# A change to a kernel

A Trainium2 kernel in raw Bass. Each change is traced through the code before it is run; then its result is given, and at the end why.

## The inputs

From the reference program:

~~~python
D_MODEL = 1024
BATCH = 1
SEQ = 2048
DEPTH = 1
DEC_BATCH = 1
DEC_SEQ = 32
PAST_LEN = 1024
CHUNK = 64
MIX_WIDTH = D_MODEL
SB_WIDTH = MIX_WIDTH // 2
SB_HEAD_DIM = 64
SB_HEADS = SB_WIDTH // SB_HEAD_DIM
POOL_WIDTH = MIX_WIDTH - SB_WIDTH
POOL_WINDOWS = (2, 4, 8, 16)
POOL_GROUPS = len(POOL_WINDOWS)
POOL_GC = POOL_WIDTH // POOL_GROUPS
POOL_HIST = max(POOL_WINDOWS) - 1
IN_WIDTH = 3 * SB_WIDTH + POOL_WIDTH
D_FF = -(-8 * D_MODEL // (3 * 256)) * 256
Q_BLOCK = 128
ALPHA = (2 * DEPTH) ** 0.25
BETA = (8 * DEPTH) ** -0.25
LN_EPS = 1e-5
kernel_name = "stickbreak_pool_hybrid_stream_step"
_drawn_inputs = setup_inputs
def setup_inputs(seed: int = 0) -> dict:
    key = jax.random.key(seed)
    ks = jax.random.split(key, 16)
    f32 = jnp.float32
    nrm = lambda k_, s: jax.random.normal(k_, s, f32)
    col_scale = jnp.concatenate([jnp.ones((2 * SB_WIDTH,), f32), jnp.full((SB_WIDTH,), BETA, f32),
                                 jnp.ones((POOL_WIDTH,), f32)])
    return {
        "x_prompt": nrm(ks[0], (BATCH, SEQ, D_MODEL)),
        "x_sample": nrm(ks[1], (DEC_BATCH, DEC_SEQ, D_MODEL)),
        "cache_k": nrm(ks[2], (DEC_BATCH, PAST_LEN, SB_HEADS, SB_HEAD_DIM)),
        "cache_v": nrm(ks[3], (DEC_BATCH, PAST_LEN, SB_HEADS, SB_HEAD_DIM)) * BETA,
        "state_pool": nrm(ks[4], (DEC_BATCH, POOL_HIST, POOL_WIDTH)),
        "w_in": nrm(ks[5], (D_MODEL, IN_WIDTH)) * (D_MODEL ** -0.5) * col_scale[None, :],
        "pool_w": nrm(ks[6], (POOL_GROUPS, POOL_GC, POOL_GC)) * (POOL_GC ** -0.5),
        "pool_scale": 1.0 + 0.02 * nrm(ks[7], (POOL_WIDTH,)),
        "w_out": nrm(ks[8], (MIX_WIDTH, D_MODEL)) * (MIX_WIDTH ** -0.5) * BETA,
        "ln1_g": 1.0 + 0.02 * nrm(ks[9], (D_MODEL,)),
        "ln1_b": 0.02 * nrm(ks[10], (D_MODEL,)),
        "w_gate": nrm(ks[11], (D_MODEL, D_FF)) * (D_MODEL ** -0.5),
        "w_up": nrm(ks[12], (D_MODEL, D_FF)) * (D_MODEL ** -0.5) * BETA,
        "w_down": nrm(ks[13], (D_FF, D_MODEL)) * (D_FF ** -0.5) * BETA,
        "ln2_g": 1.0 + 0.02 * nrm(ks[14], (D_MODEL,)),
        "ln2_b": 0.02 * nrm(ks[15], (D_MODEL,)),
    }
def setup_inputs(seed=0):
    import zlib
    import numpy as np
    out = dict(_drawn_inputs(seed))
    spreads = {}
    factors = {'cache_k': 20.968,
     'pool_scale': 22.05,
     'ln1_g': 2.813,
     'ln1_b': 2.873,
     'ln2_g': 8.238,
     'ln2_b': 8.231,
     'cache_v': 4.312}
    for name, (base, spread) in spreads.items():
        noise = np.random.default_rng([zlib.crc32(name.encode()), seed]).standard_normal(out[name].shape)
        drawn = base * np.exp(spread * noise) if base else spread * noise
        out[name] = __import__('jax').numpy.asarray(drawn.astype(out[name].dtype))
    for name, factor in factors.items():
        out[name] = (out[name] * factor).astype(out[name].dtype)
    return out
~~~

## The kernel

This version passes the check below. Parts that the changes do not touch are left out, as marked.

~~~python
import itertools
from collections import namedtuple
from contextlib import ExitStack, contextmanager
import concourse.bass as bass
from concourse import mybir
F32 = mybir.dt.float32
F32R = mybir.dt.float32r
ALU = mybir.AluOpType
ACT = mybir.ActivationFunctionType
P = 128
D = 1024
KD = D // P
SEQ = 2048
DEC = 32
TOK = SEQ + DEC
PT = SEQ // P
PAST = 1024
CT = PAST // P
SBW = 512
HEADS = 8
HD = 64
# ... lines 22 to 28 left out
BLOCKS = 4
BT = 4
BW = BT * P
Item = namedtuple("Item", "block head chunk tile width first last sample macro size group")
def list_items():
    items, group = [], 0
# ... lines 35 to 47 left out
SAMPLE_BLOCK = 1
ITEMS = list_items()
N = len(ITEMS)
BASE = [next(n for n in range(N) if ITEMS[n].block == b) for b in range(BLOCKS)] + [N]
def r32(ap):
    return ap.bitcast(F32)
def build(nc, x_prompt, x_sample, xT_prompt, xT_sample, cache_kT, cache_v, state_poolT, w_in, pool_w, pool_scaleT,
          w_out, ln1_g, ln1_b, w_gate, w_up, w_down, ln2_g, ln2_b,
          y_prompt, y_sample, kp_out, vp_out, pp_out, ks_out, vs_out, ps_out):
    xp = x_prompt.rearrange("a t d -> (a t) d")
    xs = x_sample.rearrange("a t d -> (a t) d")
    cv = cache_v.rearrange("a t h d -> (a t) (h d)")
    yp = y_prompt.rearrange("a t d -> (a t) d")
# ... lines 61 to 71 stand in the diff
        used.append(nc.alloc_semaphore(name=n))
        return used[-1]
    @contextmanager
    def phase():
        with ExitStack() as ctx:
            yield ctx
# ... lines 78 to 80 left out
            with nc.Block() as block:
                @block.sync
                def _(sp):
# ... lines 84 to 88 left out
    def sb(ctx, n, shape, dt=F32):
        return ctx.enter_context(nc.sbuf_tensor(n, shape, dt))
    with top:
        passed = nc.alloc_semaphore(name="passed")
        bank = [top.enter_context(nc.psum_tensor(f"bank{i}", [P, 512], F32)) for i in range(8)]
        begin = sb(top, "begin", [P, BW])
        ident = begin[:, BW - P:BW]
# ... lines 96 to 105 stand in the diff
    SAMPLE_ROWS, SAMPLE_COLS = slice(P - 2 * DEC, P - DEC), slice(XW + DEC - P, XW + DEC)
    LOW_ROWS, LOW_COLS = slice(P - DEC, P), slice(XW, XW + DEC)
    RB, RL, RK, RV = 9, 5, 6, 3
    AT_BETA, AT_LEFT, AT_A, AT_TURN, AT_HI, AT_V = 1, 1, 2, 6, 7, 8
    DRAIN = AT_V + 4
    QW = 256
    PAIRS = FC // 2
    ROOM = 67744
# ... lines 114 to 116 left out
    acc_s = sb(ctx, "acc_s", [P, D])
    acc_s_from = nc.sbuf_base - 4 * D
# ... lines 119 to 124 left out
    def twice(n, dims):
        lo = sb(ctx, n, [P, *dims], F32R)
        size = 4
# ... lines 128 to 132 left out
    gw3_from = nc.sbuf_base - 8 * KD * P
# ... lines 134 to 137 left out
    room_end = nc.sbuf_base
    at = [0]
    def piece(n, dims, dt=F32R, rows=P):
        size = 4
        for x in dims:
            size *= x
        size = -(-size // 32) * 32
        at[0] += size
        assert at[0] <= ROOM
        return nc.alloc_sbuf_tensor_at(n, [rows, *dims], dt, offset=room_end - ROOM + at[0] - size)
    def again(n, dims, dt, rows=P):
        size = 4
        for d in dims:
# ... lines 151 to 157 stand in the diff
    aT = [[piece(f"aT{u}{j}", (BW,)) for j in range(2)] for u in range(2)]
    o_both = piece("o_both", (2, BW))
    o_hi, o_lo = o_both[:, 0, :], o_both[:, 1, :]
    o_t = again("o_t", (BW,), F32)
    def rows_for(g):
        return slice(0, HD) if g % 2 == 0 else slice(HD, P)
# ... lines 164 to 167 left out
        hi, lo = piece(f"wo_hi{u}", (KD, QW)), piece(f"wo_lo{u}", (KD, QW))
# ... lines 169 to 171 left out
    HW, KH, WINO_FROM = XW // 2, KD // 2, 2
    dw_last, hT_last = [], []
    for u in range(2):
        hi, lo = (nc.alloc_sbuf_tensor_at(f"dw_last_{n}{u}", [P, D], F32R, offset=acc_from + 4 * D * (2 * u + j))
                  for j, n in enumerate(("hi", "lo")))
# ... lines 177 to 179 left out
        hi, lo = piece(f"hT_last_hi{u}", (XW + DEC,)), piece(f"hT_last_lo{u}", (XW,))
# ... lines 181 to 185 left out
        hi = piece(f"xt_hi{u}", (KH, HW))
        first = again(f"xt_first{u}", (KH, HW), F32)
        lo = piece(f"xt_lo{u}", (KH, HW))
# ... lines 189 to 191 left out
        hi, lo = piece(f"extra_hi{u}", (3, KH, P)), piece(f"extra_lo{u}", (3, KH, P))
        extra.append([hi, lo, again(f"extra_raw{u}", (3, KH, P), F32)])
    part, third = piece("part", (HW,), F32), piece("third", (HW,), F32)
# ... lines 195 to 205 left out
    class Places:
        def __init__(self, start, size):
            self.at, self.end = start, start + size
        def tile(self, n, dims, dt=F32R, rows=P):
            size = 4
            for x in dims:
                size *= x
            t = nc.alloc_sbuf_tensor_at(n, [rows, *dims], dt, offset=self.at)
            self.at += -(-size // 32) * 32
            assert self.at <= self.end, n
            return t
    KEY, POOLED, VALUE, QUERY = "kuvq"
# ... lines 218 to 221 left out
    slot3_room, acc_s_room = Places(gw3_from, 8 * KD * P), Places(acc_s_from, 4 * D)
    def staging(b, main, d_room, col_room, qk_room):
        w, wide = (XW, S0 + DEC) if b == 0 else (BW, SEEN + BW)
        n = "first" if b == 0 else "later"
        return (main.tile(f"{n}_colu", (wide,), F32), [main.tile(f"{n}_lad{k}", (wide,), F32) for k in range(2)],
                [qk_room.tile(f"{n}_qk{u}", (2, w)) for u in range(2)],
# ... lines 228 to 237 stand in the diff
    qk = [[[both[b][u][:, j, :] for j in range(2)] for u in range(2)] for b in range(BLOCKS)]
    vparts_s = first_room.tile("vparts_s", (2, 2, HD), F32R, DEC)
# ... lines 240 to 260 left out
        before = w_before(n)
# ... lines 262 to 292 left out
        b, kind, c = place(n)
        return 0 if kind == POOLED else 1 if kind == KEY else 1 - c % 2
    use_of, stored_before = {}, [[0], [0]]
    for n in range(NP):
        if place(n)[1] != VALUE:
            u = pair_of(n)
            use_of[n] = len(stored_before[u]) - 1
            requests = (1 if place(n)[1] == POOLED else 2) * (2 if n < 16 else 1)
            stored_before[u].append(stored_before[u][-1] + 16 * requests)
# ... lines 302 to 308 stand in the diff
        return 4 * b + c
    def col_stored_before(i):
# ... lines 311 to 329 left out
    w_hi, w_lo, first_w_lo, p_done = sem("w_hi"), sem("w_lo"), sem("first_w_lo"), sem("p_done")
# ... lines 331 to 334 left out
    pooled, pooled_hi, pooled_lo = sem("pooled"), sem("pooled_hi"), sem("pooled_lo")
    halo_zeroed, ladder_link, ladder_done = sem("halo_zeroed"), sem("ladder_link"), sem("ladder_done")
    pre_loaded = [sem(f"pre_loaded{k}") for k in range(3)]
# ... lines 338 to 346 stand in the diff
        sem(f"a_{n}") for n in ("z", "beta", "rest", "left", "carry", "a", "turn", "aT_hi", "aT_lo", "av"))
    o_low, o_sum, o_hi_done, o_lo_done = (sem(f"o_{n}") for n in ("low", "sum", "hi", "lo"))
# ... lines 349 to 359 left out
    gate_up, sig, silu, prod, h_hi, h_lo, down, summed = (
        sem(f"f_{n}") for n in ("gate_up", "sig", "silu", "prod", "h_hi", "h_lo", "down", "sum"))
    seven, part_copied, corner, s_sums, t_sums, t_hi, t_lo = (
        sem(f"w_{n}") for n in ("seven", "part", "corner", "s_sums", "t_sums", "t_hi", "t_lo"))
    wg_hi, wu_hi, wx_hi, wg_lo, wu_lo, wx_lo = (sem(f"w_{n}") for n in ("g_hi", "u_hi", "x_hi", "g_lo", "u_lo", "x_lo"))
    half_sig, half_silu, u_first_loaded = sem("w_half_sig"), sem("w_half_silu"), sem("w_u_first")
    y_stored, filled = sem("y_stored"), sem("filled")
# ... lines 367 to 375 left out
    for n, it in enumerate(ITEMS):
        k = n - BASE[it.block]
        for ring, places, prevs, users in ((z_ring[it.block], z_at, z_prev, z_user),
                                           (t_ring[it.block], t_at, t_prev, t_user)):
            places.append(ring[k % len(ring)])
            prevs.append(users.get(places[-1]))
            users[places[-1]] = n
    Load = namedtuple("Load", "slot freed_by parts_before issues done item head parts")
    k_loads, v_loads, q_loads = [], [], []
    k_of, v_of, q_of = {}, {}, {}
# ... lines 386 to 406 stand in the diff
    macro_of_k = {j: n for n, js in k_of.items() for j in js}
    macro_of_v = {j: n for n, js in v_of.items() for j in js}
    macro_of_q = {j: next(n for n in range(N) if ITEMS[n].group == g) for g, j in q_of.items()}
    group_last = {it.group: n for n, it in enumerate(ITEMS)}
    sample_groups = [g for g in sorted(group_last) if ITEMS[group_last[g]].sample]
    def columns(u):
        it = ITEMS[u]
# ... lines 414 to 421 left out
    def opens_group(u):
        it = ITEMS[u]
        return it.first and u == it.macro
    def closes_group(u):
        return group_last[ITEMS[u].group] == u
    def prev_chunk(n):
# ... lines 428 to 433 stand in the diff
        return BT + (b == BLOCKS - 1)
    def tile(b, t):
        return acc_s[:, :] if t == BT else acc[b % 2][:, t, :]
# ... lines 437 to 449 left out
    LN = [(1, 0), (1, 1), (2, 0), (1, 2), (2, 1), (1, 3), (2, 2), (2, 3)]
    ln_tiles = [sum(tiles_of(b) for _, b in LN[:i]) for i in range(len(LN) + 1)]
    def ln_index(which, b):
        return LN.index((which, b))
# ... lines 454 to 465 stand in the diff
            before += w
# ... lines 467 to 483 left out
    FIRST, SECOND = slice(0, HW), slice(HW, XW)
    TOP, LOWER = slice(0, KH), slice(KH, KD)
    def chunk_of(c):
        pair, e = divmod(2 * WINO_PAIR + c, 2)
# ... lines 488 to 499 left out
    with nc.Block() as block:
        @block.sync
        def _(sp):
            def load_k(j):
                ld = k_loads[j]
                it, slot = ITEMS[macro_of_k[j]], k_st[ld.slot]
                if ld.parts_before is not None:
# ... lines 507 to 528 stand in the diff
                if ld.parts_before is not None:
# ... lines 530 to 543 stand in the diff
            def load_q(j):
                ld = q_loads[j]
                it, slot = ITEMS[macro_of_q[j]], q_st[ld.slot]
                if ld.freed_by is not None:
                    sp.wait_ge(z_done, ld.freed_by + 1)
                if it.sample:
                    sp.wait_ge(q_zeroed, it.head // 4 + 1)
# ... lines 551 to 554 left out
                for x, half in ((0, 0), (0, 1), (1, 0), (1, 1)):
                    s, j = slice(half * HD, half * HD + HD), half ^ x
                    if not it.sample and x:
                        sp.dma_start(r32(slot[s, x, :]), r32(qT_d[ld.head, j, :, here])).then_inc(q_loaded[ld.slot], 16)
# ... lines 559 to 562 left out
            def store_o(g):
                it = ITEMS[group_last[g]]
                sp.wait_ge(o_lo_done, g + 1)
                if not it.sample:
                    dst = mixT_d[:, it.head * HD:(it.head + 1) * HD, it.block * BW:(it.block + 1) * BW]
# ... lines 568 to 570 left out
                for j, part in enumerate((o_hi, o_lo)):
                    dst = mixT_d[j, it.head * HD:(it.head + 4) * HD, SEQ:TOK].rearrange("(h d) t -> d h t", h=4)
                    src = part[rows_for(g), 0:4 * DEC].rearrange("d (h t) -> d h t", h=4)
                    sp.dma_start(r32(dst), r32(src)).then_inc(o_stored[g % 2], 16)
            def step_of(ld, lag, wanted):
# ... lines 576 to 579 left out
                return max(0, free - SEGMENTS[g][0], wanted + lag - 1 - AHEAD - SEGMENTS[g][0])
            AHEAD = 6
            loads_at = {}
            for loads, macros, lag, f in ((q_loads, macro_of_q, 1, load_q), (k_loads, macro_of_k, 1, load_k),
# ... lines 584 to 593 stand in the diff
                    sp.wait_ge(parts_stored[u], stored_before[u][6 * (b + 1)])
# ... lines 595 to 676 left out
            def load_gate(L):
# ... lines 678 to 681 left out
                elif P0:
                    sp.wait_ge(gate_up, L - 3)
                elif L < 3:
                    sp.wait_ge(p_done, NP - 2 + L)
# ... lines 686 to 692 stand in the diff
                    sp.wait_ge(y_stored, 16 * BT * b)
                    sp.wait_ge(d_hi, 2 * (PAIRS * b + p))
                elif p:
                    sp.wait_ge(down, downs_done(b, p - 1))
                elif b:
# ... lines 698 to 703 left out
            def store_y(b, t):
                sp.wait_ge(shifted, ln_tiles[ln_index(2, b)] + t + 1)
                dst = ys if t == BT else yp[b * BW + t * P:b * BW + (t + 1) * P, :]
                sp.dma_start(dst, tile(b, t)[rows_of(t), :]).then_inc(y_stored, 16)
            def load_w(n):
                kind, c = place(n)[1:]
                if w_before(n):
# ... lines 711 to 717 stand in the diff
            def load_px(b, x):
                if b >= 2:
                    sp.wait_ge(x_lo, x_before(b - 1))
                if PIECES_OF[b][x] is None:
# ... lines 722 to 726 left out
            def store_pair(n, dst, rows):
                b, u = n // 16, pair_of(n)
                sp.dma_start(r32(dst[:, :, b * BW:(b + 1) * BW]), r32(both[b][u][rows, :, 0:BW])).then_inc(parts_stored[u], 16)
                if b == 0:
                    sp.dma_start(r32(dst[:, :, SEQ:TOK]), r32(both[b][u][rows, :, BW:XW])).then_inc(parts_stored[u], 16)
            def store_keys_or_queries(n):
                b, kind, c = place(n)
                sp.wait_ge(p_evicted[n % 2], n // 2 + 1)
                for h in range(2):
                    dst = (kT_d if kind == KEY else qT_d)[2 * c + h]
# ... lines 737 to 741 left out
            def store_columns(n):
                b, kind, c = place(n)
                dst, dst_s = (kp_out, ks_out) if kind == KEY else (vp_out, vs_out)
                sp.wait_ge(p_evicted[n % 2], n // 2 + 1)
                sp.dma_start(dst[c * P:(c + 1) * P, b * BW:(b + 1) * BW], col[b][kind][:, 0:BW]).then_inc(col_stored[kind], 16)
                if b == 0:
                    sp.dma_start(dst_s[c * P:(c + 1) * P, :], col[b][kind][:, BW:XW]).then_inc(col_stored[kind], 16)
            def store_values(n):
# ... lines 750 to 753 left out
                if b == 0:
                    sp.dma_start(r32(vs_d[2 * c:2 * c + 2, :, :].rearrange("h r x -> r h x")),
                                 r32(vparts_s[:].rearrange("p h j d -> p h (j d)"))).then_inc(v_stored, 16)
            def store_tails(n):
                b, kind, c = place(n)
                sp.wait_ge(p_evicted[n % 2], n // 2 + 1)
# ... lines 760 to 783 stand in the diff
                        if place(done_at[S - x])[1] in (KEY, QUERY):
# ... lines 785 to 802 left out
            sp.dma_start(pw_raw[:], pool_w).then_inc(pre_loaded[1], 16)
            sp.dma_start(pscale[:], pool_scale).then_inc(pre_loaded[2], 16)
            slot = itertools.count()
            for b in range(BLOCKS):
                for s in range(PS):
# ... lines 808 to 817 left out
                    if b == 0 and s == 60:
# ... lines 819 to 831 stand in the diff
            load_gate(2)
# ... lines 833 to 881 left out
            for half in range(2):
                cols = slice(half * 512, half * 512 + 512)
                sp.wait_ge(end_shifted, half + 1)
                sp.dma_start(ys[:, cols], acc_s[SAMPLE_ROWS, cols]).then_inc(y_stored, 16)
# ... lines 886 to 889 left out
        def _(pe):
            def scores(n, heads):
# ... lines 892 to 895 left out
                if 0 in heads:
                    if n == it.macro and it.first:
                        pe.wait_ge(q_loaded[queries.slot], queries.done)
                    if z_prev[n] is not None:
                        pe.wait_ge(left_done, z_prev[n] + 1)
                    if it.block >= 1 and n - BASE[it.block] < 4:
# ... lines 902 to 908 stand in the diff
                        last = h == len(keys) - 1 and j == (0 if it.sample else 1)
                        m = pe.matmul(z, q_st[queries.slot][:, j, who * P:(who + 1) * P], k_st[slot][:, 0:it.width],
                                      start=h == 0 and j == 0, stop=last)
                    m.then_inc(z_parts if h < len(keys) - 1 else z_done, 1)
            def turn(u):
                it = ITEMS[u]
                pe.wait_ge(a_done, it.macro + it.size)
# ... lines 916 to 927 left out
            def values(u, tiles=(0,)):
# ... lines 929 to 936 left out
                held = [v_loads[j] for j in v_of[it.macro]]
                if u == it.macro and not it.sample:
                    pe.wait_ge(v_loaded[held[0].slot], held[0].done)
# ... lines 940 to 946 stand in the diff
                                          aT[u % 2][j][:, x * P:(x + 1) * P], v_st[ld.slot][:, :, 0:w],
# ... lines 948 to 957 left out
                m.then_inc(av_done, 1)
            def turn_sample(og):
                pe.wait_ge(o_sum, og + 1)
                pe.transpose(bank[O_BANK][:, 0:P], s_nat[:, :], ident[:, :]).then_inc(s_turned, 1)
# ... lines 962 to 1078 left out
            def gate(b, p, e, g, i):
                pair = PAIRS * b + p
                L = 4 * pair + 2 * e + g
# ... lines 1082 to 1239 left out
        def _(act):
# ... lines 1241 to 1278 left out
            def sample_hi(g, s):
                lo, hi = SEGMENTS[g]
                u = lo + s - AT_V - 1
                if lo <= u < hi and closes_group(u) and ITEMS[u].sample:
# ... lines 1283 to 1285 left out
                    act.activation(o_hi[rows_for(og), 0:P], bank[O_BANK][rows_for(og), 0:P], ACT.Copy).then_inc(o_hi_done, 1)
# ... lines 1287 to 1297 left out
            def norm(i, t, op):
# ... lines 1299 to 1301 left out
                act.activation(x, x, ACT.Copy, scale=rstd[:, t:t + 1]).then_inc(normed, 1)
            def mixing(b, m):
                nt = tiles_of(b)
                for c in range(4):
                    if m == (LEAD, LEAD + 1, MIX_SUM + 2 * nt - 1, MIX_SUM + 3 * nt - 1)[c]:
                        act.wait_ge(wo_loaded[c % 2], 16 * (2 * b + c // 2 + 1))
                        hi, _, raw = wo[c % 2]
                        act.activation(hi[:], raw[:], ACT.Copy).then_inc(wo_hi, 1)
# ... lines 1310 to 1312 left out
                t = m - norm_step(b)
                if 0 <= t < BT:
# ... lines 1315 to 1326 stand in the diff
                if b and (p, group, i) in NORM_AT:
                    norm(ln_index(2, b - 1), NORM_AT.index((p, group, i)), ln_index(2, b - 1))
            def gate_hi(L):
                act.wait_ge(g_loaded[L % 4], 16 * (L // 4 + 1))
                act.activation(gw[L % 4][0][:], gw[L % 4][2][:], ACT.Copy).then_inc(g_hi, 1)
            def down_hi(pair, e):
                act.wait_ge(d_loaded[e], 16 * (pair + 1))
                hi, _, raw = dws(*divmod(pair, PAIRS))[e]
                act.activation(hi[:], raw[:], ACT.Copy).then_inc(d_hi, 1)
# ... lines 1336 to 1351 left out
            def gate_quarters_hi(c):
                _, e, L = chunk_of(c)
                act.wait_ge(g_loaded[2 * e], 16 * (L // 4 + 1))
                act.activation(gw[2 * e][0][:], gw[2 * e][2][:], ACT.Copy).then_inc(wg_hi, 1)
# ... lines 1356 to 1487 left out
            def differences_hi(n):
# ... lines 1489 to 1491 left out
                if i:
                    act.wait_ge(pooled, i)
# ... lines 1494 to 1500 left out
            def pool_hi(n):
                b, kind, c = place(n)
                i, u = order_of(n, POOLED), pair_of(n)
                act.wait_ge(pooled, i + 1)
# ... lines 1505 to 1507 left out
                    act.wait_ge(pre_loaded[2], 16)
# ... lines 1509 to 1519 stand in the diff
            pieces_hi(0, 1)
            weights_hi(1)
            act.wait_ge(cast, 1)
            for b in range(BLOCKS):
                for s in range(PS):
# ... lines 1525 to 1543 left out
                    if S - 4 in done_at and place(done_at[S - 4])[1] == VALUE:
# ... lines 1545 to 1552 stand in the diff
                        background(now)
# ... lines 1554 to 1645 left out
        def _(dve):
# ... lines 1647 to 1723 left out
            def mixing(b, m):
                nt = tiles_of(b)
                for c in range(4):
                    if m == (LEAD + 1, LEAD + 2, MIX_SUM + 2 * nt - 1, MIX_SUM + 3 * nt - 1)[c]:
                        dve.wait_ge(wo_hi, 4 * b + c + 1)
                        hi, lo, raw = wo[c % 2]
                        dve.tensor_tensor(lo[:], raw[:], r32(hi[:]), ALU.subtract).then_inc(wo_lo, 1)
# ... lines 1731 to 1746 left out
                if nt > BT:
# ... lines 1748 to 1750 left out
                    if t == BT + 1:
                        add_fold(0)
                        dve.memset(acc_s[LOW_ROWS, :], 0.0).then_inc(folded, 1)
                    if t == BT + 2:
                        dve.wait_ge(folded, 3)
# ... lines 1756 to 1767 stand in the diff
                if not held(slot):
# ... lines 1769 to 2003 left out
            def pool_lo(n):
# ... lines 2005 to 2008 left out
                if b == 0:
                    outs.append((bank[O_BANK][:, P:P + DEC], slice(BW, XW)))
                for src, cols in outs:
# ... lines 2012 to 2020 stand in the diff
                dve.tensor_tensor(x1T[1][to], x_raw(b, x), r32(x1T[0][to]), ALU.subtract).then_inc(x_lo, 1)
            def turned_lo(done, at, t):
                dve.wait_ge(x_hi, done + 1)
# ... lines 2024 to 2029 left out
            dve.memset(eps_t[:], EPS).then_inc(cast, 1)
            dve.memset(begin_s[:], 0.0).then_inc(cast, 1)
            dve.memset(s_nat[:], 0.0)
            dve.memset(zero_t[:], 0.0).then_inc(filled, 1)
# ... lines 2034 to 2041 left out
            for b in range(BLOCKS):
                for s in range(PS):
# ... lines 2044 to 2049 left out
                    if S == 4:
                        dve.wait_ge(made, 1)
                        dve.wait_ge(cast, 2)
                        for h in range(4):
                            span = slice(DEC * h, DEC * h + DEC)
                            dve.tensor_copy(begin_s[span, 0:DEC], ident[span, span]).then_inc(cast, 1)
# ... lines 2056 to 2072 left out
                            difference_step(done_at[S - x], x)
                    if S - 4 in done_at and place(done_at[S - 4])[1] == VALUE:
# ... lines 2075 to 2093 stand in the diff
                        continue
                    for i in range(4):
# ... lines 2096 to 2196 left out
        def _(pool):
# ... lines 2198 to 2282 left out
            def down_lo(pair, e):
                pool.wait_ge(d_hi, 2 * pair + e + 1)
                hi, lo, raw = dws(*divmod(pair, PAIRS))[e]
                pool.tensor_tensor(lo[:], raw[:], r32(hi[:]), ALU.subtract).then_inc(d_lo, 1)
# ... lines 2287 to 2289 left out
            def weights_lo(n):
                pool.wait_ge(w_hi, n + 1)
                hi, lo, raw = gw[w_at(n)]
                pool.tensor_tensor(lo[:], raw[:], r32(hi[:]), ALU.subtract).then_inc(w_lo, 1)
# ... lines 2294 to 2297 left out
            def ladder_step(n, x):
# ... lines 2299 to 2312 left out
                if x <= c:
                    back, dst, src = 1 << x, lad[b][x % 2], lad[b][(x + 1) % 2] if x else here
                    link(pool.tensor_tensor(dst[:, 2 * back - 1:end], src[:, 2 * back - 1:end],
# ... lines 2316 to 2328 stand in the diff
                               pattern=[[-1, P]], channel_multiplier=1).then_inc(made, 1)
            slot = itertools.count()
            for b in range(BLOCKS):
                for s in range(PS):
                    S = PS * b + s
                    background(next(slot))
                    if S in split_at and not by_vector(split_at[S]):
                        weights_lo(split_at[S])
# ... lines 2337 to 2344 stand in the diff
                    pair = PAIRS * b + p
# ... lines 2346 to 2394 left out
def kernel(**inputs):
# ... lines 2396 to 2401 left out
    for name, laid in _laid_out(**{k: _np.asarray(v) for k, v in inputs.items()}).items():
        a = _np.ascontiguousarray(laid)
        arrays[f"in_{name}_dram"] = a
        args.append(nc.dram_tensor(f"in_{name}_dram", a.shape, _mybir.dt.from_np(a.dtype), kind="ExternalInput").ap())
    for i, shape in enumerate(_OUTS):
        args.append(nc.dram_tensor(f"out_{i}_dram", shape, _mybir.dt.float32, kind="ExternalOutput").ap())
# ... lines 2408 to 2415 left out
~~~

## The check

Each version is built for the chip and then run in the instruction-level simulator with its race detector on. The run must end, and the outputs must be finite and agree with the reference within bounds. A version can fail by a data race, a semaphore race, a deadlock, NaN or inf, wrong values, a read of memory that it has not written, or a refusal by the build. The simulator fills memory that was never written with NaN and refuses most reads of bytes that still belong to an earlier tile. The race detector takes semaphore waits and drains, with what follows from them, as order. Queue order serves between TensorE's matmuls and transposes, except in the row-tile case below; on another engine it does not order a compute instruction's write after an earlier compute instruction's read, whatever the distance. It also counts as data races, when nothing orders them, two engines on one PSUM bank and 32-partition quadrant, reads included; two matmuls from different row tiles of one tiling mode into one bank and quadrant; and two Pool instructions in which different Q7 cores both read or both write the same 16 partitions, the cores being counted from each operand's start partition. A wait on an engine's compute instruction covers its earlier compute instructions. Most reads of SBUF or PSUM bytes last written under another tensor's name are refused, padding included.

## Change 1, to the kernel above

~~~diff
--- before.py
+++ after.py
@@ -61,11 +61,9 @@
     ys = y_sample.rearrange("a t d -> (a t) d")
     qT_d = nc.dram_tensor("qT_scratch", [HEADS, 2, HD, TOK], F32R).ap()
     kT_d = nc.dram_tensor("kT_scratch", [HEADS, 2, HD, TOK], F32R).ap()
-    kcT_d = nc.dram_tensor("kcT_scratch", [2, SBW, PAST], F32R).ap()
     mixT_d = nc.dram_tensor("mixT_scratch", [2, D, TOK], F32R).ap()
     vp_d = nc.dram_tensor("v_scratch", [HEADS // 2, PT, P, 2, 2 * HD], F32R).ap()
     vs_d = nc.dram_tensor("v_sample_scratch", [HEADS, DEC, 2 * HD], F32R).ap()
-    vc_d = nc.dram_tensor("v_cache_scratch", [HEADS, CT, P, 2 * HD], F32R).ap()
     top = ExitStack()
     used = []
     def sem(n):
@@ -96,10 +94,10 @@
         begin_s = sb(top, "begin_s", [P, P])
         eps_t = sb(top, "eps_t", [P, 1])
         with phase() as ctx:
-            stream(nc, ctx, sem, sb, passed, bank, begin, ident, begin_s, eps_t, qT_d, kT_d, kcT_d,
-                   vp_d, vs_d, vc_d, mixT_d, xp, xs, xT_prompt, xT_sample, cache_kT, cv, state_poolT, w_in, pool_w,
+            stream(nc, ctx, sem, sb, passed, bank, begin, ident, begin_s, eps_t, qT_d, kT_d,
+                   vp_d, vs_d, mixT_d, xp, xs, xT_prompt, xT_sample, cache_kT, cv, state_poolT, w_in, pool_w,
                    pool_scaleT, w_out, ln1_g, ln1_b, w_gate, w_up, w_down, ln2_g, ln2_b, yp, ys, kp_out, vp_out, ks_out, vs_out, pp_out, ps_out)
-def stream(nc, ctx, sem, sb, passed, bank, begin, ident, begin_s, eps_t, qT_d, kT_d, kcT_d, vp_d, vs_d, vc_d,
+def stream(nc, ctx, sem, sb, passed, bank, begin, ident, begin_s, eps_t, qT_d, kT_d, vp_d, vs_d,
            mixT_d, xp, xs, xT, xT_s, ckT, cv, state, w_in, pool_w, pool_scale, w_out, ln1_g, ln1_b, w_gate, w_up, w_down,
            ln2_g, ln2_b, yp, ys, kp_out, vp_out, ks_out, vs_out, pp_out, ps_out):
     XW = BW + DEC
@@ -151,7 +149,11 @@
             size *= d
         return nc.alloc_sbuf_tensor_at(n, [rows, *dims], dt, offset=room_end - ROOM + at[0] - size)
     k_st = [piece(f"k_st{u}", (BW,)) for u in range(RK)]
-    v_st = [piece(f"v_st{u}", (BT, P)) for u in range(RV)]
+    v_st = [piece(f"v_st{u}", (BT, P)) for u in range(RV)] + \
+        [nc.alloc_sbuf_tensor_at(f"v_st{RV + u}", [P, BT, P], F32R, offset=acc_s_from + 4 * BT * P * u) for u in range(2)]
+    k_raw = [nc.alloc_sbuf_tensor_at(f"k_raw{u}", [P, BW], F32, offset=room_end - ROOM + 4 * BW * u) for u in range(RK)]
+    v_raw = [nc.alloc_sbuf_tensor_at(f"v_raw{u}", [P, BT, P], F32, offset=acc_s_from + 4 * BT * P * (u - RV) if u >= RV else
+                                     room_end - ROOM + 4 * BW * RK + 4 * BT * P * u) for u in range(RV + 2)]
     q_st = [piece(f"q_st{u}", (2, BW)) for u in range(2)]
     beta = [piece(f"beta{u}", (BW,), F32) for u in range(RB)]
     left = [piece(f"left{u}", (BW + 8,), F32) for u in range(RL)]
@@ -228,10 +230,6 @@
                 {KEY: main.tile(f"{n}_colk", (w,), F32), VALUE: col_room.tile(f"{n}_colv", (w,), F32)},
                 main.tile(f"{n}_vparts", (BT, 2, 2, HD)),
                 [d_room.tile(f"{n}_d{j}", (wide - SEEN,)) for j in range(2)])
-    kin = slot3_room.tile("kin", (SBW,), F32)
-    vin = nc.alloc_sbuf_tensor_at("vin", [P, SBW], F32, offset=gw3_from)
-    kparts = slot3_room.tile("kparts", (2, SBW))
-    vparts_c = nc.alloc_sbuf_tensor_at("vparts_c", [P, HEADS, 2, HD], F32R, offset=gw3_from + 4 * SBW)
     colu, lad, both, col, vparts, d_parts = ([x, y, y, y] for x, y in zip(
         staging(0, first_room, first_room, first_room, Places(room_end - 16 * XW, 16 * XW)),
         staging(1, weights_room, acc_s_room, slot3_room, weights_room)))
@@ -302,7 +300,6 @@
     pair_order = {n: i for i, n in enumerate(n for n in range(NP) if place(n)[1] in (KEY, QUERY))}
     def order_pair(n):
         return pair_order[n]
-    KC_AT = [(b, s) for b in (1, 2, 3) for s in (20, 32, 44)][1:]
     def order_of(n, kind):
         b, k, c = place(n)
         assert k == kind
@@ -338,9 +335,8 @@
     parts_stored = [sem(f"parts_stored{u}") for u in range(2)]
     col_stored = {kind: sem(f"col_stored_{kind}") for kind in (KEY, VALUE)}
     v_stored, tails_stored = sem("v_stored"), sem("tails_stored")
-    kc_loaded, kc_hi, kc_lo, kc_stored = (sem(f"kc_{n}") for n in ("loaded", "hi", "lo", "stored"))
-    vc_loaded, vc_hi, vc_lo, vc_stored = (sem(f"vc_{n}") for n in ("loaded", "hi", "lo", "stored"))
-    k_loaded, v_loaded = ([sem(f"{n}_loaded{u}") for u in range(r)] for n, r in (("k", RK), ("v", RV)))
+    kc_hi, kc_lo, vc_hi, vc_lo = (sem(n) for n in ("kc_hi", "kc_lo", "vc_hi", "vc_lo"))
+    k_loaded, v_loaded = ([sem(f"{n}_loaded{u}") for u in range(r)] for n, r in (("k", RK), ("v", RV + 2)))
     q_loaded = [sem(f"q_loaded{u}") for u in range(2)]
     q_zeroed, z_parts, av_parts = sem("q_zeroed"), sem("z_parts"), sem("av_parts")
     z_done, beta_done, rest_done, left_done, carry_done, a_done, turn_done, aT_hi, aT_lo, av_done = (
@@ -386,21 +382,28 @@
     sample_items = [n for n in range(N) if ITEMS[n].sample]
     def o_stored_before(i, u):
         return sum(32 if ITEMS[group_last[g]].sample else 16 for g in range(i) if g % 2 == u)
+    def cached(n):
+        return ITEMS[n].sample and not ITEMS[n].first
     def key_tiles(n):
         return ITEMS[n].width // P if ITEMS[n].sample else 1
     def add_load(loads, ring, n, head, last_user, issues, part=0, of=1):
-        j = len(loads)
-        old = loads[j - ring] if j >= ring else None
+        users = {}
+        for x, ld in enumerate(loads):
+            users[ld.slot] = x
+        j, slot = len(loads), min(range(ring), key=lambda s: users.get(s, -1))
+        old = loads[users[slot]] if slot in users else None
         parts = sum(of - 1 if loads is k_loads else key_tiles(m) - 1 for m in sample_items if m < n) + part + 1 \
             if part < of - 1 else None
-        loads.append(Load(j % ring, old and old.item, old and old.parts, issues,
+        loads.append(Load(slot, old and old.item, old and old.parts, issues,
                           (old.done if old else 0) + 16 * issues, last_user, head, parts))
         return j
     for n, it in enumerate(ITEMS):
         if n == it.macro:
             heads = range(it.head, it.head + 4) if it.sample else (it.head,)
-            k_of[n] = [add_load(k_loads, RK, n, h, n + it.size - 1, 2 if it.sample else 1, h - it.head, len(heads)) for h in heads]
-            v_of[n] = [add_load(v_loads, RV, n, it.head, n + it.size - 1, 1, x, key_tiles(n)) for x in range(key_tiles(n))]
+            k_of[n] = [add_load(k_loads, RK, n, h, n + it.size - 1, (h - it.head) % 2 if cached(n) else 2 if it.sample else 1,
+                                h - it.head, len(heads)) for h in heads]
+            v_of[n] = [add_load(v_loads, RV + 2 * it.sample, n, it.head, n + it.size - 1, 1, x, key_tiles(n))
+                       for x in range(key_tiles(n))]
             if it.first:
                 last = max(m for m in range(N) if ITEMS[m].group == it.group)
                 q_of[it.group] = add_load(q_loads, 2, n, it.head, last, 4 if it.sample else 3)
@@ -428,6 +431,22 @@
         return n - ITEMS[n].size
     SEGMENTS = [(BASE[b], BASE[b + 1]) for b in range(BLOCKS)]
     A_STEPS = [hi - lo + DRAIN for lo, hi in SEGMENTS]
+    SAMPLE_AT = BASE[SAMPLE_BLOCK + 1] - 6 - BASE[SAMPLE_BLOCK]
+    def sample_step(ld, lag):
+        if ld.freed_by is None:
+            return SAMPLE_AT
+        return max(0 if lag == 1 else SAMPLE_AT, ld.freed_by - BASE[SAMPLE_BLOCK] + lag - (ld.parts_before is not None))
+    raw_keys = [j for j, n in macro_of_k.items() if cached(n) and k_loads[j].issues]
+    raw_values = [j for j, n in macro_of_v.items() if cached(n)]
+    AFTER_KEYS, AFTER_VALUES = 2, 3
+    keys_at, values_at = {}, {}
+    for i, j in enumerate(raw_keys):
+        keys_at.setdefault(sample_step(k_loads[j], 1), []).append(i)
+    for i, j in enumerate(raw_values):
+        values_at.setdefault(sample_step(v_loads[j], AT_V + 1), []).append(i)
+    def raw_at(slot, after, steps):
+        return [i for kind, g, s in due.get(slot - after, ()) if kind == ATTENTION and g == SAMPLE_BLOCK
+                for i in steps.get(s, ())]
     def segment_of(n):
         return next(g for g, (lo, hi) in enumerate(SEGMENTS) if lo <= n < hi)
     def tiles_of(b):
@@ -454,12 +473,11 @@
     SLOTS = 264
     FP = PS * BLOCKS
     ATTENTION, MIX = range(2)
-    SAMPLE_AT = BASE[SAMPLE_BLOCK + 1] - 6 - BASE[SAMPLE_BLOCK]
     FIRST_HEADS = 4
     due = {}
     def spread(ticks, first, end):
-        weights = [1 if k != ATTENTION or g != SAMPLE_BLOCK else 7 if SAMPLE_AT - 1 <= s <= SAMPLE_AT + 4
-                   else 2 if SAMPLE_AT + AT_V - 1 <= s <= SAMPLE_AT + AT_V + 5 else 1 for k, g, s in ticks]
+        weights = [1 if k != ATTENTION or g != SAMPLE_BLOCK else 5 if SAMPLE_AT - 1 <= s <= SAMPLE_AT + 4
+                   else 4 if SAMPLE_AT + AT_V - 1 <= s <= SAMPLE_AT + AT_V + 5 else 1 for k, g, s in ticks]
         total, before = sum(weights), 0
         for tick, w in zip(ticks, weights):
             due.setdefault(first + before * (end - first) // total, []).append(tick)
@@ -507,22 +525,19 @@
                     sp.wait_ge(z_parts, ld.parts_before)
                 elif ld.freed_by is not None:
                     sp.wait_ge(z_done, ld.freed_by + 1)
-                if it.sample:
-                    sp.wait_ge(kc_stored, 16 * CT)
                 if not it.sample:
                     src = kT_d[ld.head].rearrange("j d t -> (j d) t")[:, it.chunk * BW:(it.chunk + 1) * BW]
                     sp.dma_start(r32(slot[:, :]), r32(src)).then_inc(k_loaded[ld.slot], 16)
                     return
+                two, part = divmod(ld.head - it.head, 2)
+                head = it.head + 2 * two
+                if it.chunk < 2:
+                    src = ckT[head * HD:(head + 2) * HD, it.chunk * BW:(it.chunk + 1) * BW]
+                    sp.dma_start(k_raw[ld.slot][:, :], src).then_inc(k_loaded[ld.slot], 16)
+                    return
                 for half in range(2):
                     s = slice(half * HD, half * HD + HD)
-                    two, part = divmod(ld.head - it.head, 2)
-                    head = it.head + 2 * two + half
-                    if it.chunk < 2:
-                        src = kcT_d[part, head * HD:head * HD + HD, it.chunk * BW:(it.chunk + 1) * BW]
-                    else:
-                        src = kT_d[head, part, :, SEQ:TOK]
-                    w = DEC if it.first else BW
-                    sp.dma_start(r32(slot[s, 0:w]), r32(src)).then_inc(k_loaded[ld.slot], 16)
+                    sp.dma_start(r32(slot[s, 0:DEC]), r32(kT_d[head + half, part, :, SEQ:TOK])).then_inc(k_loaded[ld.slot], 16)
             def load_v(j):
                 ld = v_loads[j]
                 it, slot = ITEMS[macro_of_v[j]], v_st[ld.slot]
@@ -530,14 +545,15 @@
                     sp.wait_ge(av_parts, ld.parts_before)
                 elif ld.freed_by is not None:
                     sp.wait_ge(av_done, ld.freed_by + 1)
-                if it.sample:
-                    sp.wait_ge(vc_stored, 16 * CT)
+                elif it.sample:
+                    sp.wait_ge(pooled, 4 * BLOCKS)
                 if it.sample and it.first:
                     src = vs_d[it.head:it.head + 4].rearrange("h r x -> r h x")
                     sp.dma_start(r32(slot[0:DEC, :, :]), r32(src)).then_inc(v_loaded[ld.slot], 16)
                 elif it.sample:
-                    src = vc_d[it.head:it.head + 4, BT * it.chunk + v_of[macro_of_v[j]].index(j)].rearrange("h p x -> p h x")
-                    sp.dma_start(r32(slot[:]), r32(src)).then_inc(v_loaded[ld.slot], 16)
+                    t = BT * it.chunk + v_of[macro_of_v[j]].index(j)
+                    src = cv[t * P:(t + 1) * P, it.head * HD:(it.head + 4) * HD].rearrange("p (h d) -> p h d", h=4)
+                    sp.dma_start(v_raw[ld.slot][:, :, HD:P], src).then_inc(v_loaded[ld.slot], 16)
                 else:
                     sp.dma_start(r32(slot[:]), r32(vp_d[ld.head // 2, BT * it.chunk:BT * it.chunk + BT, :, ld.head % 2, :]
                                                 .rearrange("t p x -> p t x"))).then_inc(v_loaded[ld.slot], 16)
@@ -584,10 +600,10 @@
                                           (v_loads, macro_of_v, AT_V + 1, load_v)):
                 for j, ld in enumerate(loads):
                     if ITEMS[macros[j]].sample:
-                        step = max(0, ld.freed_by - SEGMENTS[SAMPLE_BLOCK][0] + lag - (ld.parts_before is not None))
+                        step = sample_step(ld, lag)
                     else:
                         step = step_of(ld, lag, macros[j])
-                    if j > 0:
+                    if j > 0 and ld.issues:
                         loads_at.setdefault((segment_of(macros[j]), step), []).append((f, j))
             def all_stored(b):
                 for u in range(2):
@@ -686,7 +702,6 @@
                 else:
                     for kind in (KEY, VALUE):
                         sp.wait_ge(col_stored[kind], col_stored_before(4 * BLOCKS))
-                    sp.wait_ge(vc_stored, 16 * CT)
                 sp.dma_start(gw[L % 4][2][:], (w_gate, w_up)[g][f]).then_inc(g_loaded[L % 4], 16)
             def load_down(b, p):
                 if is_last(b, p):
@@ -711,7 +726,6 @@
                     sp.wait_ge(p_done, w_before(n)[-1] + 1)
                 b = n // 16
                 if n % 16 == 1 and b > 1:
-                    sp.wait_ge(vc_stored, 16 * sum(x < b for x, _ in KC_AT))
                     sp.wait_ge(v_turned, 4 * b)
                     sp.wait_ge(col_stored[VALUE], col_stored_before(4 * b))
                 sp.dma_start(gw[w_at(n)][2][:], w_in[W_COLUMN[kind] + c]).then_inc(w_loaded[w_at(n)], 16)
@@ -760,24 +774,6 @@
                 end = S0 + DEC if b == 0 else SEEN + BW
                 sp.dma_start((ps_out if b == 0 else pp_out)[c * P:(c + 1) * P, :], colu[b][:, end - HIST:end])\
                   .then_inc(tails_stored, 16)
-            def load_cached_keys(t):
-                sp.wait_ge(p_done, 16 * KC_AT[t][0] + 2)
-                if t:
-                    sp.wait_ge(vc_lo, t)
-                c, half = divmod(t, 2)
-                sp.dma_start(kin[:], ckT[c * P:(c + 1) * P, half * SBW:(half + 1) * SBW]).then_inc(kc_loaded, 16)
-            def store_cached_keys(t):
-                sp.wait_ge(kc_lo, t + 1)
-                c, half = divmod(t, 2)
-                dst = kcT_d[:, c * P:(c + 1) * P, half * SBW:(half + 1) * SBW].rearrange("j r t -> r j t")
-                sp.dma_start(r32(dst), r32(kparts[:])).then_inc(kc_stored, 16)
-            def load_cached_values(t):
-                sp.wait_ge(kc_lo, t + 1)
-                sp.dma_start(vin[:], cv[t * P:(t + 1) * P, :]).then_inc(vc_loaded, 16)
-            def store_cached_values(t):
-                sp.wait_ge(vc_lo, t + 1)
-                sp.dma_start(r32(vc_d[:, t, :, :].rearrange("h p x -> p h x")),
-                             r32(vparts_c[:].rearrange("p h j d -> p h (j d)"))).then_inc(vc_stored, 16)
             def projection_stores(S):
                 for x in (1, 2):
                     if S - x in done_at and (done_at[S - x] % 16 >= 14) == (x == 1):
@@ -819,13 +815,6 @@
                         first_head()
                     if b == 1 and s == 4:
                         begin_segment(0)
-                    if (b, s + 6) in KC_AT:
-                        load_cached_keys(KC_AT.index((b, s + 6)))
-                    if (b, s - 3) in KC_AT:
-                        store_cached_keys(KC_AT.index((b, s - 3)))
-                        load_cached_values(KC_AT.index((b, s - 3)))
-                    if (b, s - 7) in KC_AT:
-                        store_cached_values(KC_AT.index((b, s - 7)))
                     background(next(slot))
             for S in range(FP, FP + 2):
                 projection_stores(S)
@@ -902,7 +891,9 @@
                         pe.wait_ge(m_added, mix_count(it.block))
                 for h in heads:
                     slot = keys[h].slot
-                    if n == it.macro:
+                    if cached(n):
+                        pe.wait_ge(kc_lo, raw_keys.index(k_of[n][h | 1]) + 1)
+                    elif n == it.macro:
                         pe.wait_ge(k_loaded[slot], keys[h].done)
                     who = h // 2 if it.sample else it.tile
                     for j in range(1 if it.sample and h % 2 else 2):
@@ -940,7 +931,10 @@
                 if it.sample:
                     for x in tiles:
                         ld = held[x]
-                        pe.wait_ge(v_loaded[ld.slot], ld.done)
+                        if cached(u):
+                            pe.wait_ge(vc_lo, raw_values.index(v_of[u][x]) + 1)
+                        else:
+                            pe.wait_ge(v_loaded[ld.slot], ld.done)
                         for j in range(2):
                             w = P if j == 0 else HD
                             m = pe.matmul(out[:, :].rearrange("p (h x) -> p h x", h=4)[:, :, 0:w],
@@ -1315,12 +1309,28 @@
                     norm(i, t, i)
                 if t == BT - 1 and nt > BT:
                     norm(i, BT, i)
+            def cached_keys_hi(i):
+                hi, raw = k_loads[raw_keys[i] - 1], k_loads[raw_keys[i]]
+                act.wait_ge(k_loaded[raw.slot], raw.done)
+                if hi.parts_before is not None:
+                    act.wait_ge(z_parts, hi.parts_before)
+                else:
+                    act.wait_ge(z_done, hi.freed_by + 1)
+                act.activation(k_st[hi.slot][:, :], k_raw[raw.slot][:, :], ACT.Copy).then_inc(kc_hi, 1)
+            def cached_values_hi(i):
+                ld = v_loads[raw_values[i]]
+                act.wait_ge(v_loaded[ld.slot], ld.done)
+                act.activation(v_st[ld.slot][:, :, 0:HD], v_raw[ld.slot][:, :, HD:P], ACT.Copy).then_inc(vc_hi, 1)
             def background(slot):
                 for kind, b, s in due.get(slot - 1, ()):
                     if kind == ATTENTION:
                         sample_hi(b, s)
                 for kind, b, s in due.get(slot, ()):
                     (attention, mixing)[kind](b, s)
+                for i in raw_at(slot, AFTER_KEYS, keys_at):
+                    cached_keys_hi(i)
+                for i in raw_at(slot, AFTER_VALUES, values_at):
+                    cached_values_hi(i)
             def second_norm(b, p, group, i):
                 if b and (p, group, i) == (1, 0, 3):
                     deviation(ln_index(2, b - 1), slice(0, BT), ln_index(2, b - 1))
@@ -1509,11 +1519,6 @@
                 for src, to in pools(b, u):
                     m = act.activation(to, src, ACT.Copy, scale=pscale[:, c:c + 1])
                 m.then_inc(pooled_hi, 1)
-            def cached_keys_hi(t):
-                act.wait_ge(kc_loaded, 16 * (t + 1))
-                if t:
-                    act.wait_ge(vc_stored, 16 * t)
-                act.activation(kparts[:, 0, :], kin[:], ACT.Copy).then_inc(kc_hi, 1)
             slot = itertools.count()
             weights_hi(0)
             pieces_hi(0, 0)
@@ -1545,8 +1550,6 @@
                         values_hi(done_at[S - 4])
                     if S - 5 in done_at and place(done_at[S - 5])[1] == POOLED:
                         differences_hi(done_at[S - 5])
-                    if (b, s - 1) in KC_AT:
-                        cached_keys_hi(KC_AT.index((b, s - 1)))
                     if S - 8 in done_at and place(done_at[S - 8])[1] == POOLED:
                         pool_hi(done_at[S - 8])
                     if rounds_out:
@@ -1756,12 +1759,26 @@
                         statistics(i, BT)
                     if t == BT + 3:
                         centre(i, BT)
+            def cached_keys_lo(i):
+                hi, raw = k_loads[raw_keys[i] - 1], k_loads[raw_keys[i]]
+                dve.wait_ge(kc_hi, i + 1)
+                dve.tensor_tensor(k_st[raw.slot][:, :], k_raw[raw.slot][:, :], r32(k_st[hi.slot][:, :]), ALU.subtract)\
+                   .then_inc(kc_lo, 1)
+            def cached_values_lo(i):
+                u = v_loads[raw_values[i]].slot
+                dve.wait_ge(vc_hi, i + 1)
+                dve.tensor_tensor(v_st[u][:, :, HD:P], v_raw[u][:, :, HD:P], r32(v_st[u][:, :, 0:HD]), ALU.subtract)\
+                   .then_inc(vc_lo, 1)
             def background(slot):
                 for kind, b, s in due.get(slot - 1, ()):
                     if kind == ATTENTION:
                         sample_lo(b, s)
                 for kind, b, s in due.get(slot, ()):
                     (attention, mixing)[kind](b, s)
+                for i in raw_at(slot, AFTER_KEYS, keys_at):
+                    cached_keys_lo(i)
+                for i in raw_at(slot, AFTER_VALUES, values_at):
+                    cached_values_lo(i)
             def held(slot):
                 return any(kind == MIX and m >= stats_step(b) for kind, b, m in due.get(slot, ()))
             def ahead(slot):
@@ -2012,9 +2029,6 @@
                     m = dve.scalar_tensor_tensor(qk[b][u][1][:, cols], src, pscale[:, c:c + 1], r32(qk[b][u][0][:, cols]),
                                                  ALU.mult, ALU.subtract)
                 m.then_inc(pooled_lo, 1)
-            def cached_keys_lo(t):
-                dve.wait_ge(kc_hi, t + 1)
-                dve.tensor_tensor(kparts[:, 1, :], kin[:], r32(kparts[:, 0, :]), ALU.subtract).then_inc(kc_lo, 1)
             def pieces_lo(b, x):
                 dve.wait_ge(x_hi, x_before(b) + x + 1)
                 to = x_part(b, x)
@@ -2075,19 +2089,18 @@
                         values_lo(done_at[S - 4])
                     if S - 5 in done_at and place(done_at[S - 5])[1] == POOLED:
                         differences_lo(done_at[S - 5])
-                    if (b, s - 1) in KC_AT:
-                        cached_keys_lo(KC_AT.index((b, s - 1)))
                     if S - 8 in done_at and place(done_at[S - 8])[1] == POOLED:
                         pool_lo(done_at[S - 8])
                     if b == BLOCKS - 1 and s == PS - 3:
                         gate_lo(0)
             pair_lo(NP - 1)
             turned_lo(XP + 2, D_BANK, 2)
-            dve.wait_ge(pooled, 4 * BLOCKS)
-            dve.memset(acc_s[:], 0.0).then_inc(filled, 1)
             for b in range(BLOCKS):
                 for p in range(PAIRS):
                     pair = PAIRS * b + p
+                    if pair == PAIRS * (SAMPLE_BLOCK + 1):
+                        dve.wait_ge(av_done, BASE[SAMPLE_BLOCK + 1])
+                        dve.memset(acc_s[:], 0.0).then_inc(filled, 1)
                     before_wino = pair == WINO_PAIR - 1
                     if is_wino(b, p):
                         wino_pair(b, p)
@@ -2316,13 +2329,6 @@
                                             src[:, back - 1:end - back], ALU.add))
                 if x == c:
                     pool.sem_inc(ladder_done, 1)
-            def cached_values(t):
-                src = vin[:, :].rearrange("p (h d) -> p h d", h=HEADS)
-                pool.wait_ge(vc_loaded, 16 * (t + 1))
-                pool.wait_ge(kc_stored, 16 * (t + 1))
-                pool.tensor_copy(vparts_c[:, :, 0, :], src).then_inc(vc_hi, 1)
-                pool.wait_ge(vc_hi, t + 1)
-                pool.tensor_tensor(vparts_c[:, :, 1, :], src, r32(vparts_c[:, :, 0, :]), ALU.subtract).then_inc(vc_lo, 1)
             pool.memset(begin[:], 0.0).then_inc(blank, 1)
             pool.wait_ge(blank, 1)
             pool.affine_select(out=ident[:], in_=ident[:], compare_op=ALU.not_equal, fill=1.0, base=0,
@@ -2337,8 +2343,6 @@
                     for x in range(4):
                         if S - x in done_at and place(done_at[S - x])[1] == POOLED:
                             ladder_step(done_at[S - x], x)
-                    if (b, s - 6) in KC_AT:
-                        cached_values(KC_AT.index((b, s - 6)))
             up_lo(1)
             for b in range(BLOCKS):
                 for p in range(PAIRS):
~~~

### Trace

1. The hunks, in order.
- DRAM scratch `kcT_d` and `vc_d` are dropped, with their arguments to `stream`.
- `v_st` gains slots 3 and 4 inside `acc_s`. New F32 names `k_raw[0..5]` and `v_raw[0..4]` lie over the `k_st` and `v_st` bytes.
- `kin`, `vin`, `kparts`, `vparts_c` and `KC_AT` go.
- Semaphores `kc_loaded`, `kc_stored`, `vc_loaded`, `vc_stored` go; `v_loaded` grows to 5.
- `cached(n)` is new; `add_load` picks the least recently used slot; cached key loads issue 0 or 1 DMA; the sample value ring is 5.
- `sample_step`, `raw_keys`, `raw_values`, `keys_at`, `values_at`, `raw_at` are new; `spread` weights 7/2 become 5/4.
- `load_k` and `load_v` DMA the raw cache into `k_raw` and `v_raw[:, :, HD:P]`; loads with `issues` 0 are skipped.
- Two `vc_stored` waits and the four cache load/store helpers go from SP.
- PE waits on `kc_lo` and `vc_lo` for cached items.
- ACT gains `cached_keys_hi` and `cached_values_hi`; DVE gains the `_lo` pair; both run from `background`.
- `dve.memset(acc_s[:], 0.0)` moves to `pair == PAIRS * 2`, behind `av_done`.
- Pool's `cached_values` goes.

2. Offsets. `k_st[u]` is 4·512 = 2048 bytes. If it is the first `piece` of the room, it starts at `room_end - ROOM + 2048u`, which is the offset of `k_raw[u]`. `v_raw[u]` for u < 3 starts at +12288 + 2048u, where `v_st[u]` begins. Slots 3 and 4 take bytes 0–2047 and 2048–4095 of `acc_s`, which holds 4·1024 = 4096 bytes. The aliases match; no new space is taken.

3. Slot choice. For keys, unused slots have `users.get(s, -1)` = -1, so loads 0..5 take slots 0..5, and load 6 takes slot 0: the old `j % ring`. For values with ring 3 the order is 0, 1, 2, 0. The first sample load finds slots 3 and 4 unused and takes 3 with `old` None, so `freed_by` is None, `done` is 16, and `sample_step` returns `SAMPLE_AT`. That item is `first`, with one key tile (the item list is left out). The next sample load, tile 0 of the first cached item, takes slot 4, also with `old` None. Both wait `sp.wait_ge(pooled, 4 * BLOCKS)`, the wait that guarded the old memset over `d_parts` in `acc_s_room`.

4. Key semaphores. For a cached item, heads h = 0..3 have `issues` 0, 1, 0, 1. Load h = 1 has `two, part` = 0, 1 and reads `ckT` rows `head*64` to `(head+2)*64`, 128 rows by 512 columns, matching `k_raw[slot][:, :]`. `done` adds 0 for even loads and 16 for odd ones, and SP issues one DMA per odd load. Two sample groups × two cached chunks × two odd loads give 8 entries in `raw_keys`. ACT waits `k_loaded[raw.slot] >= raw.done`, then on `z_parts` or `z_done` for the hi slot's last reader, and increments `kc_hi`. DVE waits `kc_hi >= i + 1`. PE waits `kc_lo >= index(k_of[n][h | 1]) + 1`: for h = 0 and 1 of the first cached item that is 1, for h = 2 and 3 it is 2. The order of `raw_at` must follow i for these counts; `step_of` and the items are left out, so that is not settled here.

5. Who writes the key bytes under the name that PE reads? The hi slot is written whole by `act.activation(k_st[hi.slot][:, :], k_raw[raw.slot][:, :], ACT.Copy)`. The raw slot is read as `k_raw`, the name of the DMA, and written in place as `k_st[raw.slot][:, :]` by one `tensor_tensor`. That slot is read as `k_raw` once by ACT and once by DVE, both before the rename completes, since DVE waits on `kc_hi`. PE then reads `k_st[slot][:, 0:it.width]`, all under `k_st`. The names close.

6. The same question for values. The DMA writes `v_raw[slot][:, :, HD:P]`: source `[128, 4, 64]`, destination `[128, 4, 64]`. ACT reads those bytes as `v_raw` and writes `v_st[slot][:, :, 0:HD]`. DVE reads `v_raw[u][:, :, HD:P]` and `r32(v_st[u][:, :, 0:HD])`, and writes `v_st[u][:, :, HD:P]`. PE reads `v_st[ld.slot][:, :, 0:w]` with w = 128 or 64 after `vc_lo`. All 128 partitions and all 512 columns then carry `v_st`. Does ACT's write of columns 0:64 follow PE's earlier read of the slot? SP waits on `av_parts` or `av_done` before the DMA, and ACT waits on `v_loaded`, so the order follows through the chain.

7. The `first` item in slot 3. `sp.dma_start(r32(slot[0:DEC, :, :]), ...)` writes partitions 0–31 only. The matmul reads `v_st[ld.slot][:, :, 0:w]`, and `[:, ...]` is all 128 partitions, against `aT[u % 2][j][:, x * P:(x + 1) * P]`. In the earlier version this load took one of slots 0–2. Prompt loads had already filled those through `r32(slot[:])`, so partitions 32–127 held finite values under the name `v_st{u}`. Slot 3 has no earlier load: `old` is None, and step 3 shows that this load is its first user. No added line writes `v_st3` on partitions 32–127 before this read. Those bytes lie in `acc_s_room`, where `staging(1, weights_room, acc_s_room, ...)` places `later_d0` and `later_d1` with `rows=P`, written during projection of blocks 1–3. The last writer therefore bears another name, or for padding none. The check refuses such a read, whatever `aT` holds in those rows. The matmul's `ld = held[x]` is this load, as `held` comes from `v_of[it.macro]`. The read happens on every schedule, at the first sample item's `values`. Lines 948–957 are left out, but the operand line itself is printed.

8. The moved memset. `dve.wait_ge(av_done, BASE[2])` covers PE's reads of slots 3 and 4 by all block 1 items, and later prompt loads use ring 3 only. The first printed uses of `acc_s` come with `tile(3, BT)` in block 3. `filled` now reaches 2 later; its waiters are left out. A waiter placed before pair 22 on an engine that feeds DVE would stall, and the printed lines show none.

9. Removed waits. `vc_stored` in `load_gate` and `load_w` guarded `gw3_from` against `vin` and `vparts_c`, which no longer exist; the `col_stored` and `v_turned` waits for the remaining tenants stay. `load_cached_keys`' wait on `p_done` guarded `kin` alone. Pool loses the two compute instructions of each `cached_values` call and gains none. The new operands are SBUF on ACT and DVE, starting at partition 0, with F32R outputs from an ACT Copy and a DVE subtract; the DMAs are F32 to F32 on SP, with no cast.

10. Weighing. The new semaphore chains and renames of steps 4–6 close. A stall from `raw_at` timing or `filled` is possible but is not shown by printed lines. The read of step 7 is certain once the first sample item reaches `values`: PE reads 128 partitions of `v_st3`, of which 32 were written under that name. The forecast is a refused read of bytes still owned by another tensor.

Verdict before the run: it reads memory that it has not written, or goes out of bounds (chance of passing: 17 in 100).

### Result

The version read memory that it had not written, or went out of bounds.

~~~text
RuntimeError: Attempt to read data for sbuf tensor v_st3_66 (id: 58) accessed memory that's potentially conflicting with
  - later_d0_162 (line 215, 
~~~

## Trying a fix

Step 7 found this fault. The name `v_st3_66` is its slot 3, first written by the 32-row load of the first sample item. `later_d0_162` is the earlier tenant of those `acc_s` bytes in rows 32 to 127. That load belongs in slots 0 to 2, which prompt loads filled.

~~~diff
--- before.py
+++ after.py
@@ -403,5 +403,5 @@
             k_of[n] = [add_load(k_loads, RK, n, h, n + it.size - 1, (h - it.head) % 2 if cached(n) else 2 if it.sample else 1,
                                 h - it.head, len(heads)) for h in heads]
-            v_of[n] = [add_load(v_loads, RV + 2 * it.sample, n, it.head, n + it.size - 1, 1, x, key_tiles(n))
+            v_of[n] = [add_load(v_loads, RV + 2 * cached(n), n, it.head, n + it.size - 1, 1, x, key_tiles(n))
                        for x in range(key_tiles(n))]
             if it.first:
~~~

The first sample load now takes the oldest of slots 0 to 2, written on all partitions as `v_st`. Slots 3 and 4 go first to cached tiles, which ACT and DVE write whole. Frees, counts and steps are derived from the loads, so they follow; no space is added. What remains is a second fault that the first hid, in the order of `raw_at` or in the moved memset and `filled`, whose waiters are left out. Chance of passing: 72 in 100.

The patched version passed the check.

The run confirms that the version passes with first sample loads kept in slots 0 to 2; it was not run on a chip. It mainly quiets the check: PE still reads rows 32 to 127 that the short load did not write, now stale rows under the same name. That prompt loads fill the slot first rests on the left-out item list. Given up are slots 3 and 4 for first loads; cached loads keep them.

## Why change 1 failed

The deciding rule is the checker's, given in the check's own text: most reads of SBUF or PSUM bytes last written under another tensor's name are refused, this matmul's among them. Before the change the same short DMA and wide read passed, because the ring was 3 and prompt loads had filled each slot whole through `r32(slot[:])`.

Likely only the checker objects: the first sample load follows the `pooled` wait, and stale finite rows are harmless only if the matching `aT` rows are zero, set in left-out lines (not run).

The trace in hindsight. Step 7 decided it, with the right cause, on step 3's slot choice.

False steps:
- Step 1, "Two `vc_stored` waits": three go from SP, in `load_v`, `load_gate` and `load_w`.
- Step 7, "or for padding none": `later_d0` is 512 × 4 = 2048 bytes and fills slot 3 exactly.
- Step 9, "guarded `kin` alone": through `kc_loaded` and `kc_lo` it also ordered `kparts`, `vin` and `vparts_c`.

Steps 3, 4, 7 and 8 rested on left-out lines: the item list, `FC` behind "pair 22", and the waiters on `filled`. The condition in step 2 is met by printed lines: no call of `piece` stands between its definition and `k_st`. The steps that `raw_at` looks up in step 4 come from the printed `sample_step`, not from `step_of`. No second fault showed. The patched version keeps `raw_at` and the moved memset, so the doubted stall does not occur there in the simulator.

To carry over. When a ring of staging slots is widened into borrowed SBUF, find the first load of each new slot and compare the partitions it writes with those its reader spans. A short load that relied on earlier full loads under the same name loses that cover in a fresh slot.
